# A change to a kernel

A Trainium2 kernel in Tile. Each change is traced through the code before it is run; then its result is given, and at the end why.

## The inputs

From the reference program:

~~~python
D_MODEL = 1024
BATCH = 1
SEQ = 1024
DEPTH = 2
CHUNK = 64
N_META = 16
EPS = 1e-6
GLA_HEADS = 4
GLA_DV = D_MODEL // 2 // GLA_HEADS
GLA_DK = GLA_DV // 2
GLA_LOWRANK = 16
GLA_TAU = 16.0
FOX_DH = 64
FOX_HEADS = D_MODEL // 2 // FOX_DH
Q_BLOCK = 128
FORGET_BIAS_INIT = 4.0
D_FF = 128 * (-(-8 * D_MODEL // (3 * 128)))
CONV_W = 3
GLA_WIDTH = GLA_HEADS * GLA_DV
FOX_WIDTH = FOX_HEADS * FOX_DH
MIX_WIDTH = GLA_WIDTH + FOX_WIDTH
IN_SIZES = (GLA_HEADS * GLA_DK, GLA_HEADS * GLA_DK, GLA_WIDTH, GLA_WIDTH, GLA_LOWRANK,
            FOX_WIDTH, FOX_WIDTH, FOX_WIDTH, FOX_HEADS)
N_IN = sum(IN_SIZES)
kernel_name = "hymba_style_gla_fox_convffn_streaming"
_drawn_inputs = setup_inputs
def setup_inputs(seed: int = 0) -> dict:
    key = jax.random.key(seed)
    ks = jax.random.split(key, 16)
    def nrm(k, shape, scale):
        return jax.random.normal(k, shape, jnp.float32) * scale
    return {
        'x': nrm(ks[0], (BATCH, SEQ, D_MODEL), 1.0),
        'meta_tokens': nrm(ks[1], (N_META, D_MODEL), 1.0),
        'attn_norm': 1.0 + nrm(ks[2], (DEPTH, D_MODEL), 0.02),
        'w_in': nrm(ks[3], (DEPTH, D_MODEL, N_IN), D_MODEL ** -0.5),
        'w_alpha_up': nrm(ks[4], (DEPTH, GLA_LOWRANK, GLA_HEADS * GLA_DK), GLA_LOWRANK ** -0.5),
        'b_alpha': nrm(ks[5], (DEPTH, GLA_HEADS * GLA_DK), 0.1),
        'b_forget': FORGET_BIAS_INIT + nrm(ks[6], (DEPTH, FOX_HEADS), 0.5),
        'gla_norm': 1.0 + nrm(ks[7], (DEPTH, GLA_WIDTH), 0.02),
        'fox_norm': 1.0 + nrm(ks[8], (DEPTH, FOX_WIDTH), 0.02),
        'w_out': nrm(ks[9], (DEPTH, MIX_WIDTH, D_MODEL), MIX_WIDTH ** -0.5),
        'ffn_norm': 1.0 + nrm(ks[10], (DEPTH, D_MODEL), 0.02),
        'w_up': nrm(ks[11], (DEPTH, D_MODEL, 2 * D_FF), D_MODEL ** -0.5),
        'conv_w': nrm(ks[12], (DEPTH, CONV_W, 2 * D_FF), CONV_W ** -0.5),
        'conv_b': nrm(ks[13], (DEPTH, 2 * D_FF), 0.02),
        'w_down': nrm(ks[14], (DEPTH, D_FF, D_MODEL), D_FF ** -0.5),
        'final_norm': 1.0 + nrm(ks[15], (D_MODEL,), 0.02),
    }
def setup_inputs(seed=0):
    import zlib
    import numpy as np
    out = dict(_drawn_inputs(seed))
    spreads = {}
    factors = {'gla_norm': 5.837,
     'fox_norm': 3.224,
     'ffn_norm': 3.241,
     'conv_b': 3.03,
     'final_norm': 2.872}
    for name, (base, spread) in spreads.items():
        noise = np.random.default_rng([zlib.crc32(name.encode()), seed]).standard_normal(out[name].shape)
        drawn = base * np.exp(spread * noise) if base else spread * noise
        out[name] = __import__('jax').numpy.asarray(drawn.astype(out[name].dtype))
    for name, factor in factors.items():
        out[name] = (out[name] * factor).astype(out[name].dtype)
    return out
~~~

## The kernel

This version passes the check below. Parts that the changes do not touch are left out, as marked.

~~~python
from contextlib import ExitStack
import numpy as np
import concourse.bass as bass
import concourse.tile as tile
from concourse import mybir
from concourse._compat import with_exitstack
from concourse.masks import make_identity
F32 = mybir.dt.float32
F32R = mybir.dt.float32r
BF16 = mybir.dt.bfloat16
AF = mybir.ActivationFunctionType
ALU = mybir.AluOpType
# ... lines 13 to 17 left out
DEPTH = 2
META = 16
T = META + SEQ
KD = D // 128
# ... lines 22 to 24 left out
CH = [(0, 400), (400, 384), (784, 256)]
# ... lines 26 to 29 left out
CH_FOX = [(0, 344), (344, 348), (692, 348)]
SCORES = [(0, 460), (460, 464), (924, 116)]
P_BUFS = 5
NSLOT = 33
M_GK, M_GQ, M_GV, M_GR, M_REM, M_FQ, M_FK, M_FV, M_WO, M_UP = 0, 2, 4, 8, 12, 13, 17, 21, 25, 33
N_M = M_UP + 2 * NFF
# ... lines 36 to 44 left out
class Slots:
# ... lines 46 to 55 left out
    def get(self, dtype, name, shape=(128, T), first=()):
        id = next((i for i in self.free if i in first), None) or next(i for i in self.free if i not in self.lent)
# ... lines 58 to 61 left out
    def put(self, *slots):
        for s in slots:
            self.free.append(s.id)
class Slot:
    def __init__(self, t, id):
        self.t, self.id = t, id
# ... lines 68 to 75 left out
class Work:
    def __init__(self):
        self.q, self.left, self.boxes, self.debt = [], 0.0, [], 0.0
    def after(self, box):
        i = self.boxes.index(box) + 1
        return self.boxes[i] if i < len(self.boxes) else None
    def add(self, gen, cost):
        self.q.append(gen)
        self.left += cost
    def run(self, us):
        us += self.debt
        while us > 0 and self.q:
            try:
                c = next(self.q[0])
                us -= c
                self.left -= c
# ... lines 92 to 94 left out
    def drain(self):
        self.run(1e9)
        self.debt = 0.0
def mm_us(n):
    return max(n / 2400.0, 0.107) + 0.0025
class Kern:
    def __init__(self, ctx, tc, hT0, wm, wd, vec, wau, out):
        self.tc, self.nc, self.ctx = tc, tc.nc, ctx
        self.hT0, self.wm, self.wd, self.wau_d, self.out = hT0, wm, wd, wau, out
# ... lines 104 to 117 left out
        self.slots = Slots()
        self.slots.add(ctx.enter_context(tc.tile_pool(name="slots", bufs=1)), NSLOT, "s")
        dp = ctx.enter_context(tc.tile_pool(name="dr", bufs=1, space=DRAM))
        self.hd = [dp.tile([128, T], F32, name=f"hd{k}") for k in range(KD)]
        self.mixd = [dp.tile([128, T], F32, name=f"mixd{k}") for k in range(KD)]
# ... lines 123 to 128 left out
    def v(self, lyr, off, i=0, rows=slice(None)):
        o = lyr * NV + off + i
        return self.vec[rows, o:o + 1]
    def weights(self, src, slots=None, keep=None):
# ... lines 133 to 135 left out
        if slots:
            HI, LO = slots
        for k0 in range(0, nk, 4):
# ... lines 139 to 141 left out
            if slots:
                hi, lo = HI[:, k0:k0 + 4, :], LO[:, k0:k0 + 4, :]
            elif keep:
# ... lines 145 to 151 left out
            for k in range(n):
                parts.append((hi[:, k, :], lo[:, k, :]))
# ... lines 154 to 166 left out
    def stream(self, tiles):
        ahead = None
        for i, (src, f) in enumerate(tiles):
            w = ahead if ahead is not None else self.weights(src)
            ahead = self.weights(tiles[i + 1][0]) if i + 1 < len(tiles) else None
            f(w)
    def mm3(self, ps, w, x, c0, n, first, last, more=False):
        nc = self.nc
        (wh, wl), (xh, xl) = w, x
        nc.tensor.matmul(ps, wh, xh[:, c0:c0 + n], start=first, stop=False, skip_group_check=more)
# ... lines 177 to 182 left out
    def unit(self, pp, box, src, ks, xs, c0, n, evac, before=None):
        if "w" not in box:
            box["w"] = self.weights(src, box["slots"])
        if before:
            before()
        if not box.get("ahead"):
            box["ahead"] = True
            nxt = box["work"].after(box)
            if nxt is not None and "w" not in nxt:
                nxt["w"] = self.weights(nxt["src"], nxt["slots"])
        w = box["w"]
# ... lines 194 to 201 left out
    def add_tile(self, work, pp, src, xs, chunks, evac, ks=range(KD), w=None, before=None, slots=None):
        box = {"src": src, "work": work, "slots": slots}
        if w is not None:
            box["w"] = w
        work.boxes.append(box)
        for j, (c0, n) in enumerate(chunks):
            work.add(self.unit(pp, box, src, ks, xs, c0, n, evac, (before or {}).get(j)), len(ks) * 3 * mm_us(n))
# ... lines 209 to 215 left out
        for (c0, n), ps in zip(chunks, pss):
            evac(ps[:, :n], c0, n)
    def rsqrt(self, out, v, y0, a, pin=False, scale=1.0):
# ... lines 219 to 225 left out
        nc.vector.scalar_tensor_tensor(out=a, in0=y0, scalar=-0.5 * scale, in1=y0, op0=ALU.mult, op1=ALU.mult)
        nc.vector.tensor_tensor(out=a, in0=a, in1=v, op=ALU.mult)
        nc.vector.scalar_tensor_tensor(out=out, in0=a, scalar=1.5, in1=y0, op0=ALU.add, op1=ALU.mult)
    def norm_begin(self, tp, gain):
        s = self.slots
        return {"x": [(s.get(F32R, f"xh{k}"), s.get(F32R, f"xl{k}")) for k in range(KD)],
                "r": s.get(F32, "r"), "gain": gain, "tp": tp, "done": set(), "fed": set()}
    def norm_feed(self, nm, k, h, c0, n, add=None):
        self.norm_split(nm, k, h, c0, n)
        self.norm_square(nm, h, c0, n, add)
    def norm_split(self, nm, k, h, c0, n):
        nc = self.nc
        if nm["gain"] is not None:
            xh, xl = nm["x"][k]
            nc.scalar.mul(xh[:, c0:c0 + n], h, nm["gain"](k))
            nc.vector.scalar_tensor_tensor(out=xl[:, c0:c0 + n], in0=h, scalar=nm["gain"](k),
                                           in1=xh[:, c0:c0 + n].bitcast(F32), op0=ALU.mult, op1=ALU.subtract)
    def norm_square(self, nm, h, c0, n, add=None):
        nc = self.nc
        first = c0 not in nm["fed"]
        nm["fed"].add(c0)
        acc = nm["r"][:, c0:c0 + n]
        if first:
# ... lines 249 to 253 left out
    def norm_scale(self, nm, pp, c0, n, tag="mm"):
        nc = self.nc
        r = nm["r"][:, c0:c0 + n]
        if c0 not in nm["done"]:
# ... lines 258 to 267 left out
            nc.vector.tensor_scalar(out=vv[:, :n], in0=ps[:, :n], scalar1=1.0 / D, scalar2=EPS,
                                    op0=ALU.mult, op1=ALU.add)
            self.rsqrt(r, vv[:, :n], y0[:, :n], a[:, :n], nm.pop("pin", False))
        return r
    def split(self, hi, lo, src, scale=None):
        nc = self.nc
        if scale is None:
            nc.scalar.copy(hi, src)
            nc.vector.tensor_tensor(out=lo, in0=src, in1=hi.bitcast(F32), op=ALU.subtract)
        else:
            nc.scalar.mul(hi, src, scale)
            nc.vector.scalar_tensor_tensor(out=lo, in0=src, scalar=scale, in1=hi.bitcast(F32),
                                           op0=ALU.mult, op1=ALU.subtract)
    def log_sigmoid(self, dst, tmp, x, b, one):
# ... lines 282 to 285 left out
        nc.vector.tensor_scalar(out=dst, in0=x, scalar1=b, scalar2=0.0, op0=ALU.add, op1=ALU.min)
        nc.vector.tensor_tensor(out=dst, in0=dst, in1=tmp, op=ALU.subtract)
    def head(self, tiles, pp, nm, feed):
        s = self.slots
# ... lines 290 to 295 left out
        for j, (c0, n) in enumerate(CH):
            for t, (src, evac) in enumerate(tiles):
                if j == 0:
                    pair = [s.get(F32R, "wl", (128, KD, 128)) for _ in range(2)] if t else None
                    held += pair or []
                    if t == 0:
                        w.append(feed["w"] if feed else self.narrow_weights(src))
                    else:
                        w.append(self.weights(src, pair))
# ... lines 305 to 309 left out
                if feed and t == 2 and j + 1 < len(CH):
# ... lines 311 to 327 left out
                waiting.append((evac, ps, c0, n))
# ... lines 329 to 335 left out
    def gla_products(self, lyr, p, gp, pp, nm, g):
        nc = self.nc
        s = self.slots
# ... lines 339 to 343 left out
        def ev_k(ps, c0, n):
            nc.vector.tensor_tensor(out=gk[:, c0:c0 + n], in0=ps, in1=rs(c0, n), op=ALU.mult)
            if c0 + n == T:
                self.later.append(lambda: self.gla_decay(lyr, p, gp, pp, g))
        def ev_q(ps, c0, n):
            nc.vector.scalar_tensor_tensor(out=gq[:, c0:c0 + n], in0=ps, scalar=0.125, in1=rs(c0, n),
                                           op0=ALU.mult, op1=ALU.mult)
        def ev_v(hh):
            def ev(ps, c0, n):
                vt = gp.tile([128, 400], F32, tag="vt", name="vt", bufs=3)
                nc.vector.tensor_tensor(out=vt[:, :n], in0=ps, in1=rs(c0, n), op=ALU.mult)
                self.later.append(lambda: self.to_natural(pp, vt, c0, n, self.gv_store(g["gv"][hh], gvm, hh)))
            return ev
        W = lambda m: self.wm[lyr, m]
# ... lines 358 to 366 left out
    def to_natural(self, pp, src, c0, n, store):
        nc = self.nc
        t0, t1 = CTILES[[c for c, _ in CH].index(c0)]
# ... lines 370 to 379 left out
    def gla_decay(self, lyr, p, gp, pp, g):
# ... lines 381 to 384 left out
        for c0, n in CH:
# ... lines 386 to 389 left out
        nc.vector.tensor_tensor_scan(out=A[:], data0=self.reset[:], data1=B[:], initial=0.0,
                                     op0=ALU.mult, op1=ALU.add)
# ... lines 392 to 400 left out
        nc.vector.tensor_tensor(out=gk[:, :T], in0=gk[:, :T], in1=B[:], op=ALU.mult)
    def gla_steps(self, lyr, p, gp, pp, g, fill):
# ... lines 403 to 406 left out
        for (c0, n), (t0, t1) in zip([(0, META), (META, 384)] + CH[1:], [(0, 1), (1, 4)] + CTILES[1:]):
# ... lines 408 to 420 left out
            for j, r0, r1, c in chunks:
# ... lines 422 to 424 left out
                us.append(u)
# ... lines 426 to 431 left out
            for u, (j, r0, r1, c) in zip(us, chunks):
                Sn = gp.tile([128, 128], F32, tag="St", name="St", bufs=8)
                if c is None:
                    nc.vector.tensor_copy(Sn[:], u)
                else:
                    nc.vector.scalar_tensor_tensor(out=Sn[:], in0=S[:], scalar=dec[:, c:c + 1],
                                                   in1=u, op0=ALU.mult, op1=ALU.add)
                S = Sn
                Ss.append(Sn)
# ... lines 441 to 447 left out
            for hh in range(2):
# ... lines 449 to 453 left out
                nc.vector.tensor_scalar(out=vv[:rows, :nt], in0=vv[:rows, :nt], scalar1=1.0 / 128,
                                        scalar2=EPS, op0=ALU.mult, op1=ALU.add)
# ... lines 456 to 459 left out
                nc.vector.tensor_tensor(out=on[:rows, :nt, :], in0=ps,
                                        in1=y0.unsqueeze(2).to_broadcast([rows, nt, 128]), op=ALU.mult)
                ons.append(on)
            fill(3.0)
            for hh in range(2):
# ... lines 465 to 467 left out
                og = gp.tile([128, 384], F32, tag="og", name="og", bufs=2)
                nc.scalar.mul(og[:, :n], tr[:].rearrange("p a b -> p (a b)")[:, :n],
                              self.v(lyr, V_GN, 2 * p + hh))
                nc.gpsimd.dma_start(self.ogd[2 * p + hh][:, c0:c0 + n], og[:, :n])
            fill(0.7)
        self.slots.put(gk, gq, *gv)
    def fox_products(self, lyr, p, work, sp, pp, nm, q, w=None):
        nc = self.nc
        s = self.slots
        xs = nm["x"]
        rs = lambda c0, n: nm["r"][:, c0:c0 + n]
        q["qA"] = qA = [s.get(F32R, f"qA{e}") for e in range(2)]
        q["kA"] = kA = [s.get(F32R, f"kA{e}") for e in range(2)]
        q["kL"] = kL = [s.get(F32R, f"kL{e}", first=s.lent) for e in range(2)]
        q["V"] = V = [s.get(F32R, f"V{e}", (128, 8, 2, 64)) for e in range(2)]
        q["Vm"] = Vm = self.vmp.tile([FT, 2, 2, 64], F32R, tag="Vm", name="Vm", bufs=2)
        lo, hi = slice(0, 64), slice(64, 128)
        def ev_q(ps, c0, n):
            cs = slice(c0, c0 + n)
            t = sp.tile([128, 400 if self.vt_bufs == 3 else 348], F32, tag="vt", name="qt", bufs=self.vt_bufs)[:, :n]
            nc.vector.scalar_tensor_tensor(out=t, in0=ps, scalar=-0.125, in1=rs(c0, n),
                                           op0=ALU.mult, op1=ALU.mult)
            for e, (own, oth) in enumerate(((lo, hi), (hi, lo))):
                nc.scalar.copy(qA[e][own, cs], t[own])
                nc.gpsimd.tensor_tensor(out=qA[e][oth, cs], in0=t[own], in1=qA[e][own, cs].bitcast(F32),
                                        op=ALU.subtract)
        def ev_k(ps, c0, n):
            cs = slice(c0, c0 + n)
            t = sp.tile([128, 400 if self.vt_bufs == 3 else 348], F32, tag="vt", name="kt", bufs=self.vt_bufs)[:, :n]
            nc.vector.tensor_tensor(out=t, in0=ps, in1=rs(c0, n), op=ALU.mult)
            nc.scalar.copy(kA[0][:, cs], t)
            nc.gpsimd.tensor_tensor(out=kL[0][:, cs], in0=t, in1=kA[0][:, cs].bitcast(F32), op=ALU.subtract)
            if c0 + n == T:
                for k in (kA, kL):
                    for to, x, own in ((k[1], hi, hi), (k[1], lo, hi), (k[0], hi, lo)):
                        nc.sync.dma_start(to[x, :T].bitcast(F32), k[0][own, :T].bitcast(F32))
        def natural(vt, c0, n):
            t0 = 3 * [c for c, _ in CH_FOX].index(c0)
            tr = pp.tile([128, 4, 128], F32, tag="tr", name="tr")
            for j in range(3):
                o = self.start_of(t0 + j) - c0
                nc.tensor.transpose(tr[:FT, j, :], vt[:, o:o + FT], self.ident[:])
            nt = min(3, NT - 1 - t0)
            for e in range(2):
                d = slice(64 * e, 64 * e + 64)
                self.split(V[e][:FT, t0:t0 + nt, 0, :], V[e][:FT, t0:t0 + nt, 1, :], tr[:FT, :nt, d])
                if nt < 3:
                    self.split(Vm[:, e, 0, :], Vm[:, e, 1, :], tr[:FT, 2, d])
        def ev_v(ps, c0, n):
            vt = sp.tile([128, 400 if self.vt_bufs == 3 else 348], F32, tag="vt", name="vt", bufs=self.vt_bufs)
            nc.vector.tensor_tensor(out=vt[:, :n], in0=ps, in1=rs(c0, n), op=ALU.mult)
            self.later.append(lambda: natural(vt, c0, n))
        for m, ev in ((M_FQ + p, ev_q), (M_FK + p, ev_k), (M_FV + p, ev_v)):
            self.add_tile(work, pp, self.wm[lyr, m], xs, CH_FOX, ev, w=w)
# ... lines 522 to 528 stand in the diff
            nc.sync.dma_start(og[:, :n], self.ogd[h][:, c0:c0 + n])
            e = ap.tile([128, 348], F32, tag="ge", name="ge", bufs=1)
            x = ap.tile([128, 348], F32, tag="vt", name="gx", bufs=self.vt_bufs)[:, :n]
            nc.vector.tensor_tensor(out=x, in0=ps, in1=nm["r"][:, c0:c0 + n], op=ALU.mult)
            e, og = e[:, :n], og[:, :n]
            y = ap.tile([128, 348], F32, tag="gy", name="gy", bufs=1)[:, :n]
            nc.vector.tensor_scalar(out=e, in0=x, scalar1=-87.0, scalar2=None, op0=ALU.max)
            nc.scalar.activation(e, e, AF.Exp, scale=-1.0)
            nc.scalar.activation(y, e, AF.Ln, bias=self.ones[:, 0:1])
            nc.scalar.activation(y, y, AF.Exp, scale=-1.0)
# ... lines 539 to 549 stand in the diff
    @staticmethod
    def start_of(i):
        return FIRST + FT * (i - 1) if i else 0
    def fox_scores(self, e, i, q, cb, den, ap, pp):
        nc = self.nc
        rows = self.rows_of(i)
        kend = self.start_of(i) + rows
        qs = slice(kend - rows, kend)
        m = ap.tile([128, 3], F32, tag="m", name="m", bufs=4)
        Ss = []
        for c0, n in SCORES:
            if c0 >= kend:
                break
            k1 = min(c0 + n, kend)
            n = k1 - c0
            S = pp.tile([128, 512], F32, tag="S", name="S")
            nc.tensor.matmul(S[:rows, :n], q["qA"][e][:, qs], q["kA"][e][:, c0:k1], start=True, stop=False)
            nc.tensor.matmul(S[:rows, :n], q["qA"][e][:, qs], q["kL"][e][:, c0:k1], start=False, stop=True)
            ci = len(Ss)
            nc.vector.tensor_tensor_reduce(out=S[:rows, :n], in0=S[:rows, :n], in1=cb[:rows, c0:k1],
                                           scale=1.0, scalar=(BIG if ci == 0 else m[:rows, ci - 1:ci]),
                                           op0=ALU.add, op1=ALU.min, accum_out=m[:rows, ci:ci + 1])
            Ss.append((S, n))
        nch = len(Ss)
        Ps = []
        d3 = den if nch == 1 else ap.tile([128, 3], F32, tag="d3", name="d3", bufs=4)
        for ci, (S, n) in enumerate(Ss):
            if ci < 2:
                P = ap.tile([128, 4 * FT], F32, tag="P", name="P", bufs=P_BUFS)
            else:
                P = ap.tile([FT, FT], F32, tag="Ps", name="Ps", bufs=2)
            nc.scalar.activation(P[:rows, :n], S[:rows, :n], AF.Exp, scale=-1.0, bias=m[:rows, nch - 1:nch],
                                 accum_out=(den if nch == 1 else d3[:rows, ci:ci + 1]))
            Ps.append(P)
        if nch > 1:
            nc.vector.tensor_reduce(out=den, in_=d3[:rows, :nch], axis=AX.X, op=ALU.add)
        return Ps
    def fox_transposes(self, i, ci, P, PT, qoff, pp):
        nc = self.nc
        rows = self.rows_of(i)
        id_ = self.ident[:rows, :rows]
        tr = pp.tile([128, 4, 128], F32, tag="S" if ci == 2 else "tr", name="tr")
        qs = slice(qoff, qoff + rows)
        if ci == 2:
            nc.tensor.transpose(tr[:FT, 0, :FT], P[:FT, :FT], id_)
            self.split(PT[2][:, 0, :], PT[2][:, 1, :], tr[:FT, 0, :FT])
            return
        nt = min(4 * ci + 4, i + 1) - 4 * ci
# ... lines 598 to 602 left out
        self.split(PT[ci][:w, 0, at, qs], PT[ci][:w, 1, at, qs], tr[:w, at, :rows])
# ... lines 604 to 626 left out
        if last < 4 * part + 4:
            nc.scalar.copy(avs[:, e, :width], av[:, :width])
    def fox_fold(self, tiles, avs, den, ap, pp):
        nc = self.nc
        nt = len(tiles)
        rows = self.rows_of(tiles[0])
        fo = pp.tile([128, 2, 2, 2, 64], F32, tag="S", name="fo")
        for ti in range(nt):
            for e in range(2):
                w = rows
                nc.tensor.transpose(fo[:w, ti, e].rearrange("p a b -> p (a b)"),
                                    avs[:, e, FT * ti:FT * ti + w], self.ident[:])
        f = ap.tile([128, 2, 2, 64], F32, tag="ff", name="ff", bufs=1)
        nc.scalar.copy(f[:rows, :nt], fo[:rows, :nt, :, 0])
        nc.vector.tensor_tensor(out=f[:rows, :nt], in0=fo[:rows, :nt, :, 1], in1=f[:rows, :nt], op=ALU.add)
        on = sq = ap.tile([128, 2, 2, 64], F32, tag="fon", name="fon", bufs=1)
        nc.scalar.activation(sq[:rows, :nt], f[:rows, :nt], AF.Square)
        vv, d2, y0, a = (ap.tile([128, 2, 2], F32, tag=f"f{x}", name=f"f{x}", bufs=2)[:rows, :nt] for x in "vdya")
        nc.vector.scalar_tensor_tensor(out=d2, in0=den[:rows, :nt], scalar=64.0 * EPS,
                                       in1=den[:rows, :nt], op0=ALU.mult, op1=ALU.mult)
        nc.vector.tensor_reduce(out=vv, in_=sq[:rows, :nt], axis=AX.X, op=ALU.add)
        nc.vector.tensor_tensor(out=vv, in0=vv, in1=d2, op=ALU.add)
        fl = (lambda x: x) if nt == 2 else (lambda x: x[:, 0, :])
        self.rsqrt(fl(y0), fl(vv), fl(y0), fl(a), scale=1.0 / 64)
        for ti in range(nt):
            nc.vector.tensor_tensor(out=on[:rows, ti], in0=f[:rows, ti],
                                    in1=y0[:, ti, :].unsqueeze(2).to_broadcast([rows, 2, 64]), op=ALU.mult)
        return on
    def fox_store(self, lyr, p, tiles, on, ap, pp, mix):
        nc = self.nc
        n = FT * (len(tiles) - 1) + self.rows_of(tiles[-1])
        tr = pp.tile([128, 4, 128], F32, tag="S", name="tr")
        trf = tr[:].rearrange("p a b -> p (a b)")
        for ti in range(len(tiles)):
            w = self.rows_of(tiles[ti])
            nc.tensor.transpose(trf[:, FT * ti:FT * ti + w],
                                on[:w, ti].rearrange("p a b -> p (a b)"), self.ident[:w, :w])
        c0 = self.start_of(tiles[0])
        if mix is not None:
            self.split(mix[0][:, c0:c0 + n], mix[1][:, c0:c0 + n], trf[:, :n], self.v(lyr, V_XN, p))
            return
        st = ap.tile([128, 2 * FT], F32, tag="fst", name="fst", bufs=1)
        nc.scalar.mul(st[:, :n], trf[:, :n], self.v(lyr, V_XN, p))
        nc.gpsimd.dma_start(self.mixd[4 + p][:, c0:c0 + n], st[:, :n])
    def fox(self, lyr, ap, pp, qs, plan, mix3):
        nc = self.nc
        groups = ((7, 8), (5, 6), (3, 4), (1, 2), (0,))
# ... lines 674 to 680 stand in the diff
            due.setdefault((slot, kind), []).append(f)
        def run(slot, kind):
            for f in due.pop((slot, kind), ()):
# ... lines 684 to 695 stand in the diff
                p, g, e, ti = steps[n]
                tiles = groups[g]
                i = tiles[ti]
                rows = self.rows_of(i)
                if g == 0 and e == 0 and ti == 1:
                    if p:
                        self.slots.put(*cbs[p - 1])
                    cbs[p] = [self.slots.get(F32, "cb") for _ in range(2)]
                    for x in range(2):
                        nc.sync.dma_start(cbs[p][x][:, :T],
                                          self.cd[2 * p + x:2 * p + x + 1, :].to_broadcast([128, T]))
                        self.fox_mask(cbs[p][x], NT - 1)
                if e == 0 and ti == len(tiles) - 1:
                    state[p, g] = {"den": ap.tile([128, 2, 2], F32, tag="den", name="den", bufs=3)}
                st = state[p, g]
                if ti == len(tiles) - 1:
                    st[e] = {}
                with self.tc.high_priority(8):
                    Ps = self.fox_scores(e, i, qs[p], cbs[p][e], st["den"][:rows, ti, e:e + 1], ap, pp)
                if i:
                    self.fox_mask(cbs[p][e], i - 1)
                self.fox_schedule(lyr, at, n, p, e, ti, i, tiles, Ps, st, qs[p], ap, pp, mix3)
            parts = [c for c in "12" if (n, "av" + c) in due or (n, "T" + c) in due]
            work.run(fill_us / (1 + len(parts)))
            run(n, "store")
            run(n, "fold")
            for c in parts:
                run(n, "av" + c)
                run(n, "T" + c)
                work.run(fill_us / (1 + len(parts)))
        work.drain()
        self.slots.put(*cbs[3])
        self.fox_free(qs[3])
    def fox_mask(self, cb, i):
        rows, q0 = self.rows_of(i), self.start_of(i)
        x = cb[:rows, q0:q0 + rows]
        self.nc.gpsimd.tensor_tensor(out=x, in0=x, in1=self.mask[:rows, :rows], op=ALU.add)
    def fox_schedule(self, lyr, at, n, p, e, ti, i, tiles, Ps, st, q, ap, pp, mix3):
        PT = st[e]
        def T_(ci, P):
            def f():
                if ti == len(tiles) - 1 and ci == 0:
                    for key in range(2):
                        PT[key] = ap.tile([FT, 2, 4, 2 * FT], F32R, tag=f"PT{key}", name=f"PT{key}", bufs=1)
                    if i == NT - 1:
                        PT[2] = ap.tile([FT, 2, FT], F32R, tag="PT2", name="PT2", bufs=1)
                self.fox_transposes(i, ci, P, PT, FT * ti, pp)
# ... lines 743 to 770 left out
    def attention(self, lyr, nm, hsrc, chunks, feed):
        tc, nc, s = self.tc, self.nc, self.slots
        with tc.tile_pool(name=f"aps{lyr}", bufs=2, space=PSUM, reuse_waits="tile") as pp2, \
                tc.tile_pool(name=f"aps1{lyr}", bufs=1, space=PSUM, reuse_waits="tile") as pp1, \
                tc.tile_pool(name=f"vm{lyr}", bufs=2, reuse_waits="tile") as self.vmp:
# ... lines 776 to 778 left out
            qs = [{} for _ in range(4)]
            self.vt_bufs = 3
            with tc.tile_pool(name=f"gla{lyr}", bufs=1, reuse_waits="tile") as gp:
                nm["tp"] = gp
                fd = feed(self.wm[lyr, M_REM])
                self.reset = gp.tile([128, T], BF16, name="reset")
                nc.gpsimd.memset(self.reset[:], 1.0)
                nc.gpsimd.memset(self.reset[:, 0:1], 0.0)
                nc.gpsimd.memset(self.reset[:, META:T].rearrange("p (c t) -> p c t", t=64)[:, :, 0:1], 0.0)
                wau = gp.tile([96, 256], F32, name="wau")
                nc.gpsimd.dma_start(wau[:], self.wau_d[:, lyr, :])
                self.wz = wz = gp.tile([96, 256], F32R, name="wz")
                rz = gp.tile([96, T], F32R, tag="rem", name="rz")
                rem = gp.tile([128, T], F32, tag="B", name="rem")
                lc = gp.tile([128, T], F32, tag="A", name="lc")
                lr = slice(32, 40)
                def ev_rem(ps, c0, n):
                    r = self.norm_scale(nm, pp, c0, n)
                    t = gp.tile([40, 400], F32, tag="rt", name="rt", bufs=2)[:, :n]
                    nc.scalar.copy(t, ps[64:104])
                    nc.vector.tensor_tensor(out=t, in0=ps[0:40], in1=t, op=ALU.add)
                    nc.vector.tensor_tensor(out=t, in0=t, in1=r[0:40], op=ALU.mult)
                    hi, lo, hi2 = (rz[a:a + 32, c0:c0 + n] for a in (0, 32, 64))
                    nc.scalar.copy(hi, t[0:32])
                    nc.vector.tensor_tensor(out=lo, in0=t[0:32], in1=hi.bitcast(F32), op=ALU.subtract)
                    nc.gpsimd.tensor_copy(hi2, hi.bitcast(F32))
                    self.log_sigmoid(rem[lr, c0:c0 + n], lc[lr, c0:c0 + n], t[lr],
                                     self.v(lyr, V_BF, 0, lr), self.ones[lr, 0:1])
                    if c0 + n == T:
                        nc.vector.tensor_tensor_scan(out=lc[lr, :], data0=self.ones[lr, 0:1].to_broadcast([8, T]),
                                                     data1=rem[lr, :], initial=0.0, op0=ALU.mult, op1=ALU.add)
                        nc.gpsimd.dma_start(self.cd[:], lc[lr, :])
                        nc.scalar.copy(wz[:], wau[:])
                        nc.vector.tensor_tensor(out=wz[64:96, :], in0=wau[64:96, :], in1=wz[64:96, :].bitcast(F32),
                                                op=ALU.subtract)
                work = Work()
                add = lambda tiles: [self.add_tile(work, pp, src, nm["x"], CH, ev) for src, ev in tiles]
                g = [{"rem": rz}, {"rem": rz}]
                tiles = [(self.wm[lyr, M_REM], ev_rem)] + self.gla_products(lyr, 0, gp, pp, nm, g[0])
                self.head(tiles[:3], pp, nm, fd)
                if fd:
                    fd["end"]()
                add(tiles[3:])
                work.drain()
                self.flush()
                add(self.gla_products(lyr, 1, gp, pp, nm, g[1]))
                self.gla_steps(lyr, 0, gp, pp, g[0], lambda us: work.run(us * 1.6))
# ... lines 826 to 832 stand in the diff
                self.flush()
            self.att, self.vt_bufs = True, 2
            with tc.tile_pool(name=f"att{lyr}", bufs=2, reuse_waits="tile") as ap, \
                    tc.tile_pool(name=f"lent{lyr}", bufs=1, reuse_waits="tile") as lp:
                s.lent = s.add(lp, 2, f"a{lyr}_")
                box = {}
                KORD = (4, 5, 0, 1, 2, 3, 6)
# ... lines 840 to 861 stand in the diff
                        mix = box["mix"] = [(s.get(F32R, f"mh{k}"), s.get(F32R, f"ml{k}")) for k in range(KD)]
                        hT = box["hT"] = land
                        own = box["own"] = [s.get(F32R, "wl", (128, KD, 128)) for _ in range(2)]
                        boxes = [{"src": self.wm[lyr, M_WO + m], "work": w, "slots": own if m % 2 else None}
                                 for m in range(NSPLIT)]
                        boxes[0]["w"] = box["wo"]["w"]
                        w.boxes += boxes
                        def split(j):
                            c0, n = CH[j]
                            for k in KORD:
                                self.split(mix[k][0][:, c0:c0 + n], mix[k][1][:, c0:c0 + n], land[k][:, c0:c0 + n])
                            for m in range(NSPLIT):
                                nc.gpsimd.dma_start(hT[m][:, c0:c0 + n], hsrc[m][:, c0:c0 + n])
                        split(2)
                        boxes[1]["w"] = self.weights(boxes[1]["src"], own)
                        def ev(m):
                            def f(ps, c0, n):
                                h = hT[m][:, c0:c0 + n]
                                nc.vector.tensor_tensor(out=h, in0=ps, in1=h, op=ALU.add)
                            return f
                        before = {(1, 2): lambda: split(1), (1, 1): lambda: split(0)}
                        for m, j in [(m, j) for j in (2, 1, 0) for m in (0, 1)] + [(m, j) for m in (2, 3) for j in (2, 1, 0)]:
                            c0, n = chunks[j]
                            w.add(self.unit(pp, boxes[m], boxes[m]["src"], KORD, mix, c0, n, ev(m), before.get((m, j))),
                                  len(KORD) * 3 * mm_us(n))
                    return w
                self.fox(lyr, ap, pp, qs, plan, lambda: box["mix"][KD - 1])
                s.put(*box["own"])
                box["hT"].append(s.get(F32, "h7"))
            for m in range(NSPLIT, KD):
                nc.sync.dma_start(box["hT"][m][:, chunks[0][0]:T], hsrc[m][:, chunks[0][0]:T])
                s.drop(s.lent)
                s.lent = []
        self.att = self.mixing = False
        return box["mix"], box["hT"]
    def up_operand(self, lyr, j, p, fw, raws, odd):
        if (j, p) in ((2, 1), (2, 2), (3, 2), (4, 2)):
            src = fw.tile([128, 4, 128], F32, tag="raw2", name="raw2")
            self.nc.sync.dma_start(src[:], self.wm[lyr, M_UP + 2 * j][:, 4 * p - 4:4 * p, :])
            return self.up_split(src, fw, odd)
        return self.block_operand(self.wm[lyr, M_UP + 2 * j], self.wm[lyr, M_UP + 2 * j + 1], 4, j, p, fw, raws, odd, j < N_DMA_SUM)
    def block_operand(self, u, g, nk, j, p, fw, raws, odd, by_dma=False):
        nc = self.nc
        if j not in raws:
            q = raws[j] = {}
            for name, src, k0, own in (("A11", u, 0, True), ("A21", g, 0, False), ("A22", g, nk, False), ("A12", u, nk, True)):
                q[name] = self.wp.tile([128, 4, 128], F32, tag="raw", name="raw", bufs=4) if own else \
# ... lines 909 to 923 left out
        elif p == 7:
            combine("A21", "A11", "A21", ALU.subtract)
        elif p == 3:
            combine("A12", "A12", "S2", ALU.subtract)
        src = q[{1: "A11", 2: "A12", 3: "A12", 4: "A22", 5: "S1", 6: "S2", 7: "A21"}[p]]
        return self.up_split(src, fw, odd, nk)
    def up_split(self, src, fw, odd, nk=4):
# ... lines 931 to 937 left out
    def ffn_up(self, lyr, mix, hT, pp, fw, halves, o0, during_last):
        nc, s = self.nc, self.slots
# ... lines 940 to 951 left out
        def put(x, k, src, lo=None):
# ... lines 953 to 969 left out
        def ensure(i):
            while len(ops) < min(i + AHEAD + 1, len(seq)):
                ops.append(self.up_operand(lyr, *seq[len(ops)], fw, raws, len(ops) % 2))
# ... lines 973 to 977 left out
        def scale(h):
# ... lines 979 to 985 left out
            nc.vector.tensor_scalar(out=two(vv), in0=used(ps), scalar1=1.0 / D, scalar2=EPS, op0=ALU.mult, op1=ALU.add)
            self.rsqrt(r, vv, y0, a)
        def first_operand(k):
            h = hT[k][:, sl[0]]
            nc.vector.scalar_tensor_tensor(out=h, in0=h, scalar=gain(k), in1=acc[:, sl[0]], op0=ALU.mult, op1=ALU.mult)
            put(1 + k // 4, k % 4, h)
        turn = {1: (), 3: (4, 5), 4: (6,), 5: (7, 0), 6: (1,), 7: (2, 3)}
        def wout(i, h):
            m = orders[h][i]
            k0 = KD - 1 if m < NSPLIT else 0
            def f(w):
                if h == 1 and i == KD - 1:
                    ensure(0)
                ps = bank2("wo", (0, 1, 2, 0, 1, 3, 2, 1)[i] if h else i % 4)
# ... lines 1000 to 1016 left out
                else:
                    nc.vector.scalar_tensor_tensor(out=diff(m - 4), in0=x, scalar=gain(m), in1=half(gt, m % 2),
                                                   op0=ALU.mult, op1=ALU.subtract)
# ... lines 1020 to 1029 left out
        def wout_weights(h, i):
# ... lines 1031 to 1033 left out
            w = self.weights(self.wm[lyr, M_WO + m][:, KD - 1 if m < NSPLIT else 0:KD, :], keep=keep.get(m))
# ... lines 1035 to 1049 left out
        def make_t2():
            operand(6)
            for k in range(4):
                x, y = diff(k), lowk[k][:, t0]
                nc.vector.tensor_tensor(out=x, in0=x, in1=acc[:, t1], op=ALU.mult)
# ... lines 1055 to 1067 left out
        def make_t1():
            operand(5)
            for k in range(4):
                x, y = highk[k][:, t1], lowk[k][:, t0]
                nc.vector.scalar_tensor_tensor(out=x, in0=x, scalar=gain(4 + k), in1=acc[:, t1], op0=ALU.mult, op1=ALU.mult)
# ... lines 1073 to 1080 left out
        before = {1: second_half, 2: make_t2, 7: make_t3, 8: make_n4, 11: make_t1, 14: make_b22}
        st = {}
        def conv(hb, idx):
# ... lines 1084 to 1086 left out
            for i in (1, 0):
                a = max(o0, 2 - i)
                o = t[:, a:T]
                nc.vector.scalar_tensor_tensor(out=o, in0=hb[:, a - 2 + i:T - 2 + i], scalar=cw(i), in1=o,
                                               op0=ALU.mult, op1=ALU.add)
            s.put(hb)
            return t
        def evacuate(j, p):
            q = st[j]
            add = lambda out, ps: nc.vector.tensor_tensor(out=two(out), in0=used(ps), in1=two(out), op=ALU.add)
# ... lines 1097 to 1104 left out
            elif p == 6:
                copy(q["u"][:, t1])
            elif p == 7:
                q["g"] = s.get(F32, "hg")
                copy(q["g"][:, t1])
            elif p == 4:
                copy(q["g"][:, t0])
            elif p == 3:
# ... lines 1113 to 1119 left out
                nc.vector.tensor_tensor(out=uo, in0=uo, in1=go, op=ALU.mult)
# ... lines 1121 to 1126 left out
        for i, (j, p) in enumerate(seq):
# ... lines 1128 to 1131 left out
            bank, first = {2: "y", 5: "x", 3: "x"}.get(p, "a"), p in (1, 2, 5)
            if first:
# ... lines 1134 to 1136 left out
            for k in range(4):
                hi_, lo_ = (X[p][e][k // 2].t[:, k % 2, :] for e in range(2))
                for c in range(2):
                    self.mm3(ps[:, c, :n], w[k], (hi_, lo_), c * n, n, first and k == 0, k == 3, not first)
# ... lines 1141 to 1145 left out
    def prepare(self, halves, acts, X):
        nc, s = self.nc, self.slots
# ... lines 1148 to 1170 left out
        def fetch():
            if loads:
                ahead.append(loads.pop(0)[1]())
        def use():
            return ahead.pop(0)
        for kind, g0, ng in GROUPS + (("r",) + LAST,):
# ... lines 1177 to 1190 left out
            for k0 in range(0, nk, 2):
                m = min(2, nk - k0)
                def put(p, src):
# ... lines 1194 to 1197 left out
                    X[g0][p].append(([hi, lo] if m == 2 else [hi], h, l))
# ... lines 1199 to 1229 left out
    def pump(self, n, keep=0):
        s = self.slots
# ... lines 1232 to 1234 left out
    def down_blocks(self, lyr, g0, ng, X, pp, fw, halves, after):
        nc, s = self.nc, self.slots
# ... lines 1237 to 1247 left out
        def ensure(i):
            while len(ops) < min(i + 1, len(seq)):
                j, p = seq[len(ops)]
                ops.append(self.block_operand(wd(2 * j), wd(2 * j + 1), nk, j, p, fw, raws, len(ops) % 2))
        def evacuate(j, p):
            q = st[j]
            add = lambda out, ps: nc.vector.tensor_tensor(out=two(out), in0=ps[:, :pieces, :n], in1=two(out), op=ALU.add)
# ... lines 1255 to 1258 left out
            elif p == 2:
                add(q["u"][:, t0], q["y"])
            elif p == 6:
                copy(q["u"][:, t1])
            elif p == 7:
# ... lines 1264 to 1266 left out
            elif p == 4:
# ... lines 1268 to 1270 left out
            elif p == 3:
# ... lines 1272 to 1275 left out
        def run():
            for i, (j, p) in enumerate(seq):
# ... lines 1278 to 1297 left out
                elif j and p == 5:
                    self.pump(1, 4)
        return ensure, run
    def ffn_down(self, lyr, pp, fw, halves, acts, X, ids):
        nc, s = self.nc, self.slots
# ... lines 1303 to 1307 left out
        def load_residual():
            for k in range(KD):
                hT.append(s.get(F32, f"h{k}", first=ids))
# ... lines 1311 to 1344 left out
        for kind, g0, ng in GROUPS:
            if kind == "s":
                parts.append((g0, ng))
                continue
            if not parts or not isinstance(parts[-1], list):
                parts.append([])
            parts[-1] += [(kind, g0, ng, m) for m in range(KD)]
        def fetch(tiles):
            if len(ahead) < len(tiles):
                _, g0, ng, m = tiles[len(ahead)]
                ahead.append(self.weights(self.wd[lyr, m][:, g0:g0 + ng, :]))
# ... lines 1356 to 1384 left out
    def down_last(self, lyr, hT, pp, dchunks, acts, at_end, es):
        nc, s = self.nc, self.slots
        g0, ng = LAST
        w, held = [], []
        for m in range(KD):
# ... lines 1390 to 1392 left out
            w.append(self.weights(self.wd[lyr, m][:, g0:g0 + ng, :], [x[:, m % 2, :, :] for x in pair]))
        nxt = at_end()
        a = [acts[j] for j in range(g0, g0 + ng)]
        for c0, n in dchunks:
            for m in range(KD):
# ... lines 1398 to 1402 left out
                final = nxt["gain"] is None
                if final and c0 + n == T and m >= KD // 2:
                    sq = nxt["tp"].tile([128, 256], F32, tag="sql", name="sql", bufs=4)[:, :n]
                    nc.scalar.activation(sq, h, AF.Square)
                    nxt.setdefault("late", []).append(sq)
# ... lines 1408 to 1411 left out
                elif m == 3 and c0 != dchunks[0][0]:
# ... lines 1413 to 1425 left out
    def final(self, nm, hT, pp, c0, n, pool=3):
# ... lines 1427 to 1433 left out
        for k in range(KD):
            t = self.slots.get(F32, "ot")
            h = hT[k][:, c0:c0 + n]
            if on_pool[k]:
                nc.gpsimd.tensor_tensor(out=t[:, :n], in0=h, in1=r, op=ALU.mult)
            else:
                nc.vector.scalar_tensor_tensor(out=t[:, :n], in0=h, scalar=gain(k), in1=r, op0=ALU.mult, op1=ALU.mult)
            (nc.scalar if k % 2 else nc.sync).dma_start(self.out[k, :, c0 - META:c0 - META + n], t[:, :n])
            self.slots.put(t)
    def run(self):
        tc, nc, s = self.tc, self.nc, self.slots
        nm = self.norm_begin(None, lambda k: self.v(0, V_AN, k))
        def feed(src):
            land = [s.get(F32, "hin") for _ in range(KD)]
            part = lambda j, k: (land[k][:, CH[j][0]:sum(CH[j])], *CH[j])
            def load(j):
                c0, n = CH[j]
                for k in range(KD):
                    nc.sync.dma_start(land[k][:, c0:c0 + n], self.hT0[k, :, c0:c0 + n])
            w = self.narrow_weights(src)
            return {"w": w, "load": load,
                    "split": lambda j: [self.norm_split(nm, k, *part(j, k)) for k in range(KD)],
                    "square": lambda j: [self.norm_square(nm, *part(j, k), nc.vector if j == 0 or (j == 1 and k % 2) else None) for k in range(KD)],
                    "end": lambda: s.put(*land)}
        hsrc = [self.hT0[k] for k in range(KD)]
        for lyr in range(DEPTH):
            last = lyr == DEPTH - 1
            chunks = CH_LAST if last else CH
            mix, hT = self.attention(lyr, nm, hsrc, chunks, feed)
            o0 = CH_OUT[0][0] if last else 0
            dch = CH_OUT if last else CH
# ... lines 1465 to 1468 left out
            with tc.tile_pool(name=f"ffn{lyr}", bufs=1, reuse_waits="tile") as fp, \
                    tc.manual_schedule(engines={mybir.EngineType.PE}):
                ids = s.add(fp, 6, f"e{lyr}_")
                with tc.tile_pool(name=f"ups{lyr}", bufs=1, space=PSUM, reuse_waits="tile") as pp, \
                        tc.tile_pool(name=f"up{lyr}", bufs=7, reuse_waits="tile") as fw:
# ... lines 1474 to 1476 left out
                with tc.tile_pool(name=f"dps{lyr}", bufs=8, space=PSUM, reuse_waits="tile") as pp, \
                        tc.tile_pool(name=f"down{lyr}", bufs=1, reuse_waits="tile") as dp:
# ... lines 1479 to 1493 left out
def kernel_body(ctx: ExitStack, tc: tile.TileContext, hT0, wm, wd, vec, wau, out):
    Kern(ctx, tc, hT0, wm, wd, vec, wau, out).run()
def layout(x, meta_tokens, attn_norm, w_in, w_alpha_up, b_alpha, b_forget, gla_norm, fox_norm, w_out,
# ... lines 1497 to 1503 left out
    wm = cols.reshape(DEPTH, KD, 128, N_M, 128).transpose(0, 3, 2, 1, 4)
# ... lines 1505 to 1518 left out
    return {"hT0": hT0, "wm": wm, "wd": wd, "vec": vec, "wau": wau}
_OUTS = [((KD, 128, SEQ), 'float32')]
def kernel(**inputs):
# ... lines 1522 to 1526 left out
    for name, a in layout(**{k: np.asarray(v) for k, v in inputs.items()}).items():
        a = np.ascontiguousarray(a)
        arrays[f"in_{name}_dram"] = a
        args.append(nc.dram_tensor(f"in_{name}_dram", a.shape, mybir.dt.from_np(a.dtype), kind="ExternalInput").ap())
    for i, (shape, dtype) in enumerate(_OUTS):
        dt = mybir.dt.from_np(np.dtype(dtype))
        args.append(nc.dram_tensor(f"out_{i}_dram", shape, dt, kind="ExternalOutput").ap())
# ... lines 1534 to 1538 left out
~~~

## The check

Each version is built for the chip and then run in the instruction-level simulator with its race detector on. The run must end, and the outputs must be finite and agree with the reference within bounds. A version can fail by a data race, a semaphore race, a deadlock, NaN or inf, wrong values, a read of memory that it has not written, or a refusal by the build. The simulator fills memory that was never written with NaN and refuses most reads of bytes that still belong to an earlier tile. Tile gives a tile its slot at its first write; tiles of one tag take their slots in the order in which the code first writes them, while other ready work may be reordered; a deadlock over slots is found when the kernel is built.

## Change 1, to the kernel above

~~~diff
--- before.py
+++ after.py
@@ -522,7 +522,7 @@
             w = None
     def fox_free(self, q):
         self.slots.put(*q["qA"], *q["kA"], *q["kL"], *q["V"])
-    def gr_products(self, lyr, h, work, ap, pp, nm, dst=None):
+    def gr_products(self, lyr, h, work, ap, pp, nm, w=None):
         nc = self.nc
         def ev(ps, c0, n):
             og = ap.tile([128, 348], F32, tag="gog", name="gog", bufs=2)
@@ -539,11 +539,9 @@
             nc.vector.tensor_tensor(out=og, in0=x, in1=og, op=ALU.mult)
             nc.vector.scalar_tensor_tensor(out=e, in0=e, scalar=1.0, in1=y, op0=ALU.add, op1=ALU.mult)
             nc.vector.scalar_tensor_tensor(out=y, in0=e, scalar=-2.0, in1=y, op0=ALU.add, op1=ALU.mult)
-            to = og if dst is None else dst[:, c0:c0 + n]
-            nc.vector.scalar_tensor_tensor(out=to, in0=y, scalar=-1.0, in1=og, op0=ALU.mult, op1=ALU.mult)
-            if dst is None:
-                nc.gpsimd.dma_start(self.mixd[h][:, c0:c0 + n], og)
-        self.add_tile(work, pp, self.wm[lyr, M_GR + h], nm["x"], CH_FOX if dst is None else CH_FOX[::-1], ev)
+            nc.vector.scalar_tensor_tensor(out=og, in0=y, scalar=-1.0, in1=og, op0=ALU.mult, op1=ALU.mult)
+            nc.gpsimd.dma_start(self.mixd[h][:, c0:c0 + n], og)
+        self.add_tile(work, pp, self.wm[lyr, M_GR + h], nm["x"], CH_FOX if h < 3 else CH_FOX[::-1], ev, w=w)
     @staticmethod
     def rows_of(i):
         return FT if i else FIRST
@@ -674,7 +672,7 @@
         steps = [(p, g, e, ti) for p in range(4) for g in range(5) for e in range(2)
                  for ti in reversed(range(len(groups[g])))]
         first = [steps.index((p, 0, 0, 1)) for p in range(4)]
-        starts = [f + 4 for f in first] + [first[3] + 8, len(steps) + 8]
+        starts = [f + 4 for f in first] + [first[3] + 6, len(steps) + 8]
         cbs, state, due = {}, {}, {}
         work, p_next = plan(-1), 0
         def at(slot, kind, f):
@@ -684,12 +682,14 @@
                 f()
         for n in range(len(steps) + 8):
             if p_next < 5 and n == starts[p_next]:
-                work.drain()
+                if p_next != 3:
+                    work.drain()
                 if 0 < p_next < 4:
                     self.fox_free(qs[p_next - 1])
-                work = plan(p_next)
+                work = plan(p_next) or work
                 p_next += 1
-            fill_us = work.left / max(starts[p_next] - n, 1)
+            until = starts[4 if p_next == 3 and n >= first[3] else p_next]
+            fill_us = work.left / max(until - n, 1)
             for kind in ('av0', 'T0'):
                 run(n, kind)
             if n < len(steps):
@@ -826,7 +826,7 @@
                 work.drain()
                 self.flush()
                 self.fox_products(lyr, 0, work, gp, pp, nm, qs[0])
-                coming = {"src": self.wm[lyr, M_FQ + 1], "slots": None}
+                coming = {"src": self.wm[lyr, M_GR], "slots": None}
                 work.boxes.append(coming)
                 self.gla_steps(lyr, 1, gp, pp, g[1], lambda us: work.run(us * 1.3))
                 work.drain()
@@ -840,22 +840,24 @@
                 def plan(p):
                     w = Work()
                     if p < 0:
-                        return w
-                    if p < 3:
-                        self.fox_products(lyr, p + 1, w, ap, pp, nm, qs[p + 1], None if p else coming["w"])
-                        self.gr_products(lyr, p, w, ap, pp, nm)
+                        self.gr_products(lyr, 0, w, ap, pp, nm, coming["w"])
+                    elif p < 3:
+                        self.fox_products(lyr, p + 1, w, ap, pp, nm, qs[p + 1])
+                        self.gr_products(lyr, p + 1, w, ap, pp, nm)
+                        if p == 2:
+                            box["wo"] = {"src": self.wm[lyr, M_WO], "slots": None}
+                            w.boxes.append(box["wo"])
                     elif p == 3:
                         self.mixing = True
                         land = box["land"] = [s.get(F32, f"h{k}") for k in range(KD - 1)]
-                        for k in (4, 5, 0, 1, 2):
-                            nc.gpsimd.dma_start(land[k][:, :T], self.mixd[k][:])
-                        self.gr_products(lyr, 3, w, ap, pp, nm, land[3])
-                        box["wo"] = {"src": self.wm[lyr, M_WO], "slots": None}
-                        w.boxes.append(box["wo"])
+                        for k in KORD:
+                            c0, n = CH[2]
+                            nc.gpsimd.dma_start(land[k][:, c0:c0 + n], self.mixd[k][:, c0:c0 + n])
+                        return None
                     elif p == 4:
                         land = box["land"]
-                        for c0, n in reversed(CH):
-                            nc.gpsimd.dma_start(land[6][:, c0:c0 + n], self.mixd[6][:, c0:c0 + n])
+                        for k in KORD:
+                            nc.gpsimd.dma_start(land[k][:, 0:CH[2][0]], self.mixd[k][:, 0:CH[2][0]])
                         for x in nm["x"]:
                             s.put(*x)
                         s.put(nm["r"])
~~~

### Trace

1. The hunks in order.
   - `gr_products` loses `dst`, gains `w`, always stores `og` to `mixd[h]`, and reverses `CH_FOX` only for h = 3.
   - `starts[4]` goes from `first[3] + 8` to `first[3] + 6`.
   - The drain at `p_next == 3` is skipped, a None plan keeps the old `work`, and `until` may be `starts[4]`.
   - `coming` becomes the `M_GR` tile.
   - `plan(-1)` queues gate 0, `plan(p)` for p < 3 queues fox p+1 and gate p+1, and the `wo` box moves to p = 2.
   - `plan(3)` loads columns 784..1039 of seven `mixd` tiles into `land`. `plan(4)` loads columns 0..783.

2. Slot numbers. Each p has 2*(2+2+2+2+1) = 18 steps, so `first` = 0, 18, 36, 54 and there are 72 steps. `starts` = 4, 22, 40, 58, 60, 80, and the loop covers n = 0..79. At n = 4, `p_next` is 0, so the gate 0 work is drained before `plan(0)`. After `plan(4)`, `p_next` is 5 and `starts[5]` = 80 is a legal index. The guard `p_next < 5` ends the planning.

3. Does `coming["w"]` exist when `plan(-1)` reads it? `coming` is appended to `work.boxes` after the three fox boxes. The first unit of the V box takes `nxt = box["work"].after(box)` and fills `nxt["w"]`. The `work.drain()` after `gla_steps` guarantees that this unit has run. `src` is `self.wm[lyr, M_GR]`, the tile that `gr_products(lyr, 0, ...)` names with `M_GR + h`. Pair 1's fox products now get `w` None, and `if "w" not in box` fetches their weights. Both weight sources match.

4. Gate 0 reads `self.ogd[0]`, which `gla_steps` stored for p = 0, before `fox`. `nm["x"]` and `nm["r"]` live until `plan(4)`. `gog`, `vt`, `ge` and `gy` come from `ap`, already open, with `vt_bufs` = 2. `og` is now both input and output of one VectorE instruction with identical elementwise addresses, which is what the old branch did for dst None. The GpSimd DMA then reads it, and Tile orders that. No engine or memory rule is crossed, since all these operands are in SBUF.

5. Are qs[3] contents written before pair 3 reads them? `plan(2)` at n = 40 queues 12 units of about 3.5 us, 42.4 us in all: q, k, v, then gate 3. For n = 40..53 `until` is 58, so 14/18 of the work, about 33.0 us, has been issued when n = 54 begins. The nine fox units take 31.8 us. Thus q and k are complete well before the scores at n = 54, and v's last evacuation is issued too. `natural` for that last chunk is deferred through `self.later`. It serves key tiles 6 to 8, used only in the later parts of the transposed products. The flush lines in `unit` are left out, so its exact place cannot be shown. The pace from n = 54 falls from 2.35 to 1.57 us a slot, less than one slot of delay for a flush in the next unit.

6. Does skipping the drain at n = 58 let `plan(3)` read `mixd[3]` too early? About 9.4 us remain at n = 54. With `until` = 60, n = 54..57 issue 4/6 of it, leaving 3.1 us. Gate 3 runs `CH_FOX[::-1]`: (692,348), (344,348), (0,344). The first unit is complete when 7.1 us remain. Its evacuation stores columns 692..1039, which contain the 784..1039 now loaded. The store is issued earlier, and Tile's tracking of the DRAM tile orders the load after it. The Trainium skill (DMA page) says two DMAs on one queue are not ordered by the queue and that a wait on the first one's semaphore is needed; Tile generates that wait from the tracked dependence. This closes for `mixd[3]`.

7. `mixd[6]` for columns 784..1039. FT is 116 and FIRST 112, since P is `4 * FT` against 464 and 112 + 8*116 = 1040. Tiles 7 and 8 cover 808..1039, and tiles 5 and 6 cover 576..807. For p = 2 these are steps 36..39 and 40..43. The loop bound permits a store at most 8 slots after its step, so by n = 51 both stores are issued. The read is at 58. `mixd[4]` and `mixd[5]` are older, and gates 0, 1 and 2 were drained at n = 4, 22 and 40.

8. `mixd[6]` for columns 0..783 at n = 60. The last p = 2 group is (0,), at steps 52 and 53. Its store must run in n <= 59, a delay of at most 6 slots after step 53. Formerly the load was at 62, so 8 slots were allowed. The scheduling lines that state the delay (743 to 770) are left out. What is printed: `fox_free(qs[2])` at 58 means that the last value products come no later than n = 57, delay 4. Within a slot `store` runs before `fold`, and `fold` before the `av1` and `av2` products. Products at 57 would give a fold at 58 and a store at 59, which fits exactly. Tile 0 has one key part only, so its products need no later part. The loop's tail of 8 permits a longer delay but does not prove one. This remains the least certain place.

9. `mixd[3]` for columns 0..783 at n = 60. `p_next` is 4, so `work.drain()` is executed before `plan(4)`. The slots at n = 58 and 59 also divide by 2 and 1. All three gate 3 chunks are stored before the loads, and `nm["x"]` and `nm["r"]` are put back only after that drain. At n = 58, `plan(3) or work` retains the old queue, so no unit is dropped.

10. Coverage of `land`: `KORD` = (4,5,0,1,2,3,6) names all seven, and 0..783 with 784..1039 covers 1040 columns. `split(2)` in `plan(4)` reads `CH[2]`, loaded at 58. `split(1)` and `split(0)` read 400..783 and 0..399, loaded at 60 before they are issued. `land` slots are taken at the same call as before, after qs[2] is freed, so slot demand does not grow. In the second layer the same loads cover every `CH` piece.

11. `box["wo"]`: it follows gate 3's box in the same `Work`. Gate 3's first unit fills its `"w"`, and `plan(4)` reads it after that. No other weight fetch lies between, so its tiles are not asked to rotate while it waits. `mixing` becomes true at 58 while part of gate 3 remains; formerly all of gate 3 ran with it true, so neither value is foreign to that tile.

12. Weighing. No certain fault was found. The riskiest access is the `plan(4)` load of `mixd[6]` columns 0..111, which needs pair 2's last store by n = 59. The bound at `fox_free` and the run order of store and fold make that plausible. Should the delay be longer, layer 0 would read unwritten DRAM. The `mixd[3]` load at 58 is closed by the count in step 6, and the remaining gate columns by the drain at 60. A pass is forecast.

Verdict before the run: it passes the check (chance of passing: 79 in 100).

### Result

The version passed the check.

## Why change 1 passed

A near version read memory that it had not written, or went out of bounds:

~~~text
RuntimeError: Attempt to read data for sbuf tensor h6_6081 (id: 904) accessed memory that's potentially conflicting with
  - hin_191 (line 60, id: 33)
  - V0_3725 (line 60, id: 548)
~~~

From that version to this one:

~~~diff
--- before.py
+++ after.py
@@ -851,5 +851,5 @@
                         self.mixing = True
                         land = box["land"] = [s.get(F32, f"h{k}") for k in range(KD - 1)]
-                        for k in KORD[:-1]:
+                        for k in KORD:
                             c0, n = CH[2]
                             nc.gpsimd.dma_start(land[k][:, c0:c0 + n], self.mixd[k][:, c0:c0 + n])
@@ -857,5 +857,5 @@
                     elif p == 4:
                         land = box["land"]
-                        for k in KORD[:-1]:
+                        for k in KORD:
                             nc.gpsimd.dma_start(land[k][:, 0:CH[2][0]], self.mixd[k][:, 0:CH[2][0]])
                         for x in nm["x"]:
~~~

Seven `land` tiles are taken at `plan(3)` and all are read by `for k in KORD` in `split(j)`, so each needs a write over all 1040 columns. `KORD` is (4, 5, 0, 1, 2, 3, 6). The load at slot 58 covers columns 784..1039 and the load at slot 60 covers 0..783, both for every k.

The near version looped over `KORD[:-1]` in both places and dropped k = 6. The old dedicated `land[6]` load is gone too, so nothing filled h6 before `split(j)` reads it. Its slot had earlier held `hin` and `V0`, the two tiles the message names when h6 is read. The reading instruction is not named; likely it is the split of `land[6]`.

The rule that decides it comes from the check and the message: the simulator refuses most reads of bytes that still belong to earlier tiles, and this read of h6 was one of them.

Timing could also have broken it. `starts[4]` is now 60, and the `work.drain()` at that slot stays because only `p_next != 3` guards it, so gate 3's stores are issued before columns 0..783 are loaded. The last `mixd[6]` store must be issued by slot 59. Its delay is set in left-out lines; the pass agrees with it.

On a chip. No chip run of this version is shown, and a pass in the simulator leaves that open.

The trace in hindsight. Step 10 decided it: `KORD` names all seven tiles and the two loads cover 1040 columns. Step 12 ranked the `mixd[6]` timing as riskier, while the near version failed on the coverage of that same tile 6.

Some sums in steps 5 and 6 are slightly off: "42.4 us in all" is 4 × (3.50 + 2 × 3.54) = 42.3, the nine fox units take 31.7 and not 31.8, and 7.0 us and not 7.1 remain after gate 3's first unit. The slots that follow from them do not move.

Step 11 drew a false conclusion about `mixing`. Formerly gate 3 ran wholly with it true, so the false value, under which gate 3 now starts, is new to that tile. The lines that read `mixing` are left out; the pass shows only that the change did no harm in the simulator.

Step 8 rested on left-out scheduling lines, and step 5 on the left-out place of the flush. The pass settles for the simulator that the last `mixd[6]` store comes before its load, and that v's deferred chunk arrives in time.

To carry over. When dedicated loads of single tiles are folded into one loop over an index tuple, check that the tuple names every tile that the later consumer reads and that the column ranges cover its whole width. Then check that each store of the source columns that the moved load reads is issued before that load.
